# A change to a kernel

A Trainium2 kernel in raw Bass. Each change is traced through the code before it is run; then its result is given, and at the end why.

## The inputs

From the reference program:

~~~python
D_MODEL = 1024
BATCH = 1
SEQ = 256
DEPTH = 1
HEAD_DIM = 64
DILATED_GROUPS = ((128, 1), (512, 4), (2048, 16))
N_DIL = len(DILATED_GROUPS)
HEADS_PER_GROUP = 8
N_ATTN_HEADS = N_DIL * HEADS_PER_GROUP
ATTN_WIDTH = N_ATTN_HEADS * HEAD_DIM
ATTN_OUT_WIDTH = HEADS_PER_GROUP * HEAD_DIM
ATTN_BLOCK = 128
N_REL_BUCKETS = 32
REL_MAX_DISTANCE = 2048
D_INNER = 2 * D_MODEL
SSM_HEAD_DIM = 64
N_SSM_HEADS = D_INNER // SSM_HEAD_DIM
N_SSM_GROUPS = 4
HEADS_PER_SSM_GROUP = N_SSM_HEADS // N_SSM_GROUPS
D_STATE = 128
CONV_WIDTH = 4
SSD_CHUNK = 128
XBC_WIDTH = D_INNER + 2 * N_SSM_GROUPS * D_STATE
N_BRANCHES = 2
D_FF = -(-8 * D_MODEL // (3 * 256)) * 256
IN_PROJ_WIDTH = 3 * ATTN_WIDTH + D_INNER + XBC_WIDTH + N_SSM_HEADS + N_BRANCHES * D_MODEL
EPS = 1e-6
DEPTH_2 = 4
GRID_W = 64
CTX_LEN = 256
N_MIXERS = 3
D_FF_2 = 4 * D_MODEL
GLA_HEADS = 4
GLA_KEY_DIM = D_MODEL // 2
GLA_VAL_DIM = D_MODEL
GLA_DK = GLA_KEY_DIM // GLA_HEADS
GLA_DV = GLA_VAL_DIM // GLA_HEADS
def setup_inputs(seed=0):
    out = dict(first_inputs(seed))
    for name, value in second_inputs(seed + 1).items():
        if name != "x":
            out[name + "_2"] = value
    return out
def setup_inputs(seed=0):
    import zlib
    import numpy as np
    out = dict(_drawn_inputs(seed))
    spreads = {}
    factors = {'norm1_w': 2.782,
     'conv_b': 3.427,
     'ssm_norm_w': 4.72,
     'norm2_w': 3.795,
     'g_norm_mix_2': 5.091,
     'g_norm_mlp_2': 3.401,
     'gla_b_g_2': 4.261,
     'gla_g_head_2': 8.0,
     'conv_b_pw1_2': 43.289,
     'conv_b_dw_2': 37.326,
     'conv_ln_g_2': 43.538,
     'conv_ln_b_2': 178.795,
     'conv_b_pw2_2': 64.0,
     'attn_g_q_2': 28.379,
     'attn_g_k_2': 25.991,
     'd_skip': 2.9}
    for name, (base, spread) in spreads.items():
        noise = np.random.default_rng([zlib.crc32(name.encode()), seed]).standard_normal(out[name].shape)
        drawn = base * np.exp(spread * noise) if base else spread * noise
        out[name] = __import__('jax').numpy.asarray(drawn.astype(out[name].dtype))
    for name, factor in factors.items():
        out[name] = (out[name] * factor).astype(out[name].dtype)
    return out
~~~

## The kernel

This version passes the check below. Parts that the changes do not touch are left out, as marked.

~~~python
from contextlib import ExitStack
import numpy as np
import concourse.bass as bass
from concourse import mybir
F32 = mybir.dt.float32
F32R = mybir.dt.float32r
ALU = mybir.AluOpType
ACT = mybir.ActivationFunctionType
AX = mybir.AxisListType
P = 128
D = 1024
KC = D // P
S = 256
T2 = 2 * S
# ... lines 15 to 21 left out
HD = 64
GROUP_HEADS = 8
DILATIONS = (1, 4, 16)
NG = len(DILATIONS)
# ... lines 26 to 39 left out
GH = 4
DV = 256
GCH = 64
# ... lines 43 to 53 left out
VEC, NVEC = layout([
# ... lines 55 to 59 left out
CST, NCST = layout([("ident", P), ("ones", P), ("tri", P), ("blocks", P), ("causal", GCH), ("anticausal", GCH),
# ... lines 61 to 107 left out
class Role:
    def __init__(self, eng, sems):
        self.eng, self.sems, self.n = eng, sems, {}
    def value(self, key):
        return self.n.get(key, 0)
    def next(self, name, k=1, key=None):
        key = key or "w " + name
        self.n[key] = self.n.get(key, 0) + k
        return self.sems[name], self.value(key)
    def made(self, name, k=1):
        self.n["m " + name] = self.n.get("m " + name, 0) + k
        return self.sems[name], k
    def answered(self, made, taken):
        return self.sems[taken], self.value("m " + made)
    def own(self, name):
        return self.sems[name], self.value("m " + name)
SEMS = (["raw_loaded%d" % i for i in range(RAW)] + [
    "first_loaded", "params_loaded", "tables_loaded", "x_loaded", "ctx_loaded", "first_summed", "rel_table", "rel_stored", "rel_loaded0", "rel_loaded1", "wg2_loaded",
    "rope_loaded", "result_ready", "stored",
    "cond_ready", "mod_ready", "mod_taken", "mod_rows", "mod_rows_taken", "hi_ready", "lo_ready", "chunk_ready", "chunk_taken", "part_ready", "part_hi", "part_lo",
    "dve_step", "act_step", "norm_input", "square_ready", "square_summed", "sum_ready", "stat_read", "rstd_ready",
    "gate_ready", "rel_rows", "cin_ready", "conv_ready", "xbc_ready",
    "scores_ready", "piece_ready", "fill_taken", "z_sig", "z_gated", "logits_taken", "neg_max", "exp_ready", "recip_ready", "probs_ready", "turned_ready",
    "turned_taken", "values_ready",
    "y_gated", "gates_used", "dt_abs", "dt_log", "dta_ready", "sums_ready", "xs_turned", "xs_taken", "b_turned", "b_taken",
    "toend_in", "toend_exp", "toend_ready", "state_ready", "state_taken", "cb_ready", "cb_taken",
    "spread_ready", "gap_ready", "decay_ready", "spread_exp", "mix_ready", "y_ready", "y_taken",
    "zg_ready", "z_ready", "zlog_ready", "cum_ready", "expb_ready", "gaps_ready", "kd_exp", "kd_ready",
# ... lines 136 to 142 stand in the diff
        u.extend((what, k) for k in range(n))
    run("q", 6)
    run("k", 6)
    run("v", 6)
# ... lines 147 to 218 left out
def place(nc, ctx):
    b = Buffers()
    def sb(stack, name, shape, dt=F32):
        return stack.enter_context(nc.sbuf_tensor(name, shape, dt))
    b.vec = sb(ctx, "vec", [P, NVEC])
    b.cst = sb(ctx, "cst", [P, NCST])
# ... lines 225 to 228 left out
    b.part = [sb(ctx, f"part{i}", [P, T2]) for i in range(4)]
# ... lines 230 to 234 left out
    b.sg = [sb(ctx, f"sg{i}", [P, T2]) for i in range(2)]
    b.small = sb(ctx, "small", [P, 64])
# ... lines 237 to 243 left out
            b.bias = [sb(st, "bias", [P, 2 * NG, S])[:], b.x[:, 0:2 * NG, S:T2]]
# ... lines 245 to 271 left out
    with ExitStack() as st:
# ... lines 273 to 278 left out
        two = lambda name, shape: [[sb(st, f"{name}{i}{j}", shape) for j in range(2)] for i in range(2)]
# ... lines 280 to 282 left out
        b.gs2 = [[b.sg[i][:, j * DV:(j + 1) * DV] for j in range(2)] for i in range(2)]
# ... lines 284 to 288 left out
        b.tapw = [sb(st, f"tapw{i}", [P, 4 * n, 32]) for i, n in enumerate(TAP_GROUPS)]
    with ExitStack() as st:
        b.rope = sb(st, "rope", [P, P + 2 * S])
        b.aqk = sb(st, "aqk", [P, 12, T2])
# ... lines 293 to 299 stand in the diff
PIECES = ((0, 2, 7, 0), (1, 0, 6, 0), (0, 0, 4, 0), (1, 1, 6, S), (0, 1, 4, S), (1, 2, 7, S))
# ... lines 301 to 309 stand in the diff
def chunks_of(n):
    return [j for j in range(2 * KC) if parts_by(n - 1) < 4 * (j + 1) <= parts_by(n)]
def gates_of(b, n):
    if n < 4:
        return b.x[:, 2 * n:2 * n + 2, S:T2]
    if n < 6:
        return b.sg[n - 4][:].rearrange("p (a t) -> p a t", t=S)
# ... lines 317 to 325 left out
        return [b.silu[:, KC - 1 - n, :] for n in range(5)]
    return [a[:] for a in b.part] + [b.rstd[:]]
def join_bank(k):
    return 4 if k < KC - 2 else k - (KC - 2)
# ... lines 330 to 335 stand in the diff
    sp.dma_start(b.x[:, :, 0:S], dram["x"][:, :, 0:S]).then_inc(R.sems["x_loaded"], 16)
    sp.dma_start(b.cst[:, o:o + w], dram["cst"][:, o:o + w]).then_inc(R.sems["first_loaded"], 16)
    sp.dma_start(b.vec[:, 0:KC], dram["vec"][:, 0:KC]).then_inc(R.sems["first_loaded"], 16)
    wall, ring = dram["wall"], dram["ring"]
    split, plain, at = places(ring)
    for pos in range(len(ring)):
# ... lines 342 to 349 left out
        if pos == 1:
            sp.dma_start(b.vec[:, KC:NVEC], dram["vec"][:, KC:NVEC]).then_inc(R.sems["params_loaded"], 16)
            sp.dma_start(b.cst[:, 0:o], dram["cst"][:, 0:o]).then_inc(R.sems["params_loaded"], 16)
            sp.dma_start(b.cst[:, o + w:NCST], dram["cst"][:, o + w:NCST]).then_inc(R.sems["params_loaded"], 16)
# ... lines 354 to 362 left out
def products(nc, b, R, pe, ring):
    mm = nc.tensor.matmul
    g = {"chunks": 0, "unit": 0, "norms": 0, "mods": 0}
    split, plain, at = places(ring)
    bank = b.bank
    cst = lambda name: b.cst[:, CST[name][0]:CST[name][0] + CST[name][1]]
    ident, ones, tri = cst("ident"), cst("ones"), cst("tri")
    def three(out, w, x, first, last):
        (wh, wl), (xh, xl) = w, x
        mm(out, wh, xh, start=first, stop=False)
        mm(out, wh, xl, start=False, stop=False)
        return mm(out, wl, xh, start=False, stop=last)
    def unit(x, t, kc=KC, k0=0, tokens_out=False, fresh=False, single=False,
# ... lines 376 to 378 left out
        for c in range(1 if single else 2):
# ... lines 380 to 389 left out
            else:
                tiles = t // P // 2
# ... lines 392 to 417 left out
        for _ in range(n):
# ... lines 419 to 450 left out
    def norm_sum(t, n=KC):
# ... lines 452 to 457 left out
        mm(bank[4][:, 0:t], ones, b.part[(n - 1) % 2][:, 0:t], start=False, stop=True).then_inc(*R.made("sum_ready"))
# ... lines 459 to 464 left out
    stage(6, b.xn1, S, fresh=True)
# ... lines 466 to 468 left out
    for gr in range(NG):
        last = mm(bank[(4, 6, 7)[gr]][0:GROUP_HEADS, 0:384], b.relb[:, gr * GROUP_HEADS:(gr + 1) * GROUP_HEADS],
                  b.rel[:, 0:384], start=True, stop=True)
    last.then_inc(*R.made("rel_rows"))
    stage(6, b.xn1, S)
    stage(6, b.xn1, S, tokens_out=True)
# ... lines 475 to 494 left out
        for _ in range(n):
            next(parts, None)
    def scores(n):
        j, qt = PAIRS[n]
        nk = P * (qt + 1)
        if n:
            pe.wait_ge(*R.next("logits_taken"))
        for odd, gr, o, col in PIECES:
            c, base = gr * 4 + j, HD * odd
            if (odd, gr) == (1, 2):
                pe.wait_ge(*R.own("piece_ready"))
            last = mm(bank[o][:, col:col + nk], b.qk[base:base + HD, c, qt * P:(qt + 1) * P],
                      b.qk[base:base + HD, 12 + c, 0:nk], start=True, stop=True)
# ... lines 508 to 511 left out
    def values(n):
        j, qt = PAIRS[n]
        pe.wait_ge(R.sems["turned_taken"], sum(len(turned_groups(q)) for _, q in PAIRS[:n + 1]))
        if qt == 0 and j:
            pe.wait_ge(R.sems["part_ready"], KC + j)
        tiles = [(gr, kt) for gr in range(NG) for kt in range(qt + 1)]
        for i, (gr, kt) in enumerate(tiles):
            for odd in range(2):
                base, col = HD * odd, (gr * GROUP_HEADS + 2 * j + odd) * HD
                last = mm(bank[5][base:base + HD, qt * P:(qt + 1) * P], b.v[:, kt, col:col + HD],
                          b.turned[:, odd * len(tiles) + i, :], start=(i == 0), stop=(i == len(tiles) - 1))
                if i == len(tiles) - 1:
                    last.then_inc(*R.made("values_ready"))
    def turn(n):
        j, qt = PAIRS[n]
        for group in turned_groups(qt):
            m = R.value("m turned_ready")
# ... lines 529 to 538 stand in the diff
    for n in range(len(PAIRS)):
        if n + 1 < len(PAIRS):
            scores(n + 1)
# ... lines 542 to 554 stand in the diff
    pe.wait_ge(R.sems["chunk_taken"], 2 * at["gates"])
    def turn_xs(n):
        ct, gr = n // SSM_G, n % SSM_G
        if n >= 2:
            pe.wait_ge(*R.next("xs_taken"))
        for c in range(4):
            last = nc.tensor.transpose(bank[4 + gr % 2][:, c * P:(c + 1) * P],
                                       b.xs[:, gr * 4 + c, ct * P:(ct + 1) * P], ident)
        last.then_inc(*R.made("xs_turned"))
    def cb(ct):
        for gr in range(SSM_G):
            last = mm(bank[4 * ct][:, gr * P:(gr + 1) * P], b.bc[:, gr, ct * P:(ct + 1) * P],
                      b.bc[:, SSM_G + gr, ct * P:(ct + 1) * P], start=True, stop=True)
        last.then_inc(*R.made("cb_ready"))
    def spread_sums(n):
        ct, quad = n // 8, n % 8
        for h in range(4):
            last = mm(bank[5 + n % 2][:, h * P:(h + 1) * P],
                      b.dt[:, 2, ct, quad * 4 + h:quad * 4 + h + 1].to_broadcast([P, P]), tri,
# ... lines 574 to 604 left out
        last = mm(bank[6][:, ct * 64 + 32:ct * 64 + 64], ones, b.dt[:, 2, ct, :], start=True, stop=True)
    last.then_inc(*R.made("sums_ready"))
    for gr in range(SSM_G):
        last = nc.tensor.transpose(bank[7][:, gr * P:(gr + 1) * P], b.bc[:, gr, 0:P], ident)
# ... lines 609 to 615 left out
    for gr in range(SSM_G):
# ... lines 617 to 638 left out
    stage(1, b.big, S, fresh=True)
    group_sum(3)
    stage(3, b.big, S)
    stage(4, b.big, S, k0=KC, fresh=True)
    stage(4, b.big, S, fresh=True)
    norm_sum(S)
    for p, n in enumerate((8, 8, 6)):
        stage(n, b.xn1, S, fresh=(p == 0))
        stage(4, b.big, S, kc=n, fresh=True)
# ... lines 648 to 683 left out
        stage(1, b.xn, T2, fresh=True, single=True)
        pe.wait_ge(R.sems["chunk_taken"], 2 * at[("gla_qk", i // 3)])
        stage(4, b.xn, T2, beside=first_gates)
        stage(4, b.xn, T2, tokens_out=True, beside=first_weights)
        for _ in slow_unit(b.xn, t):
# ... lines 689 to 750 left out
    def conv():
# ... lines 752 to 774 left out
        stage(8, b.xn, T2, fresh=True, between=join_before, beside=depthwise_before)
# ... lines 776 to 781 left out
        mm(bank[5][:, :], ones, b.dw[:, KC - 1, :], start=False, stop=True).then_inc(*R.made("mean_ready"))
# ... lines 783 to 788 left out
        stage(4, b.xn, T2, fresh=True)
    def attention():
        def head_sums(u):
            for n, c in enumerate(HEADS_OF_BLOCK[u]):
                pe.wait_ge(*R.next("head_squares"))
                if u:
                    pe.wait_ge(*R.next("qstat_read"))
                mm(bank[4 + n][:, :], cst("blocks"), b.part[n][:, :], start=True, stop=True) \
                    .then_inc(*R.made("heads_summed"))
        def rotate(u):
            if u == 0:
                pe.wait_ge(R.sems["rope_loaded"], 16)
            for n, c in enumerate(HEADS_OF_BLOCK[u]):
                pe.wait_ge(*R.next("qn_ready"))
                if u:
                    pe.wait_ge(*R.next("rot_taken"))
                mm(bank[6 + n][:, 0:S], b.rope[:, 0:P], b.aqk[:, c, 0:S], start=True, stop=True) \
                    .then_inc(*R.made("rot_ready"))
# ... lines 807 to 811 left out
        def scores(n):
            j, qt = PAIR_STEPS[n]
            keys = slice(0, T2) if qt < 2 else slice(S, T2)
            if n >= 2:
                pe.wait_ge(*R.next("exp_ready", 2))
            for odd in range(2):
                base = HD * odd
                mm(bank[SCORE_BANKS[n % 2][odd]][:, 0:keys.stop - keys.start],
                   b.aqk[base:base + HD, j, qt * P:(qt + 1) * P],
# ... lines 821 to 845 stand in the diff
        stage(1, b.xn, T2, tokens_out=True, beside=lambda k: heads_before(2))
        stage(4, b.xn, T2, beside=lambda k: heads_before(3 + k))
        pe.wait_ge(R.sems["chunk_taken"], 2 * at["att_out"])
        scores(0)
        head_sums(6)
        rotate(5)
        rotate(6)
        pe.wait_ge(*R.next("rot_taken", 2))
# ... lines 854 to 868 stand in the diff
        if i == LAYERS - 1:
            norm_sum(t)
            return
# ... lines 872 to 888 left out
def splits_and_functions(nc, b, R, act, ring):
    fn = nc.scalar.activation
    g = {"unit": 0, "taken": 0, "part": 0}
    blocks, plain, at = places(ring)
    bank = b.bank
    def tables():
        nc.scalar.preload_act_table_set("natural_log_exp_and_others")
    def split():
# ... lines 897 to 901 left out
        nc.scalar.copy(b.whi[u % SPL][:], b.raw[pos % RAW][:]).then_inc(*R.made("hi_ready"))
        g["unit"] += 1
    def part(dst, src=None, width=None, by_chunk=None):
        if by_chunk is None:
            act.wait_ge(*R.next("part_ready"))
        else:
            act.wait_ge(R.sems["chunk_taken"], by_chunk)
        src = b.part[g["part"] % 4][:, 0:width] if src is None else src
        nc.scalar.copy(dst, src).then_inc(*R.made("part_hi"))
        g["part"] += 1
    def chunk():
        act.wait_ge(*R.next("chunk_ready", 1, "evac"))
    def room():
        act.wait_ge(R.sems["chunk_taken"], R.value("evac") + (-2))
# ... lines 916 to 930 left out
    def squares(src, t, n=KC):
        act.wait_ge(*R.next("norm_input"))
        act.wait_ge(R.sems["part_lo"], R.value("m part_hi"))
        for c in range(n):
            square(c, src(c), t)
    def taken_squares(t):
        def body(k):
            for c in range(2):
                R.n["evac"] += 1
                act.wait_ge(R.sems["chunk_taken"], R.value("evac"))
# ... lines 941 to 946 left out
    def rstd_of(t, width):
        act.wait_ge(*R.next("sum_ready"))
        fn(b.rstd[:, 0:t], bank[4][:, 0:t], ACT.Ln, bias=b.small[:, 63:64], scale=1.0 / width) \
            .then_inc(*R.made("stat_read"))
        act.wait_ge(*R.own("stat_read"))
        fn(b.rstd[:, 0:t], b.rstd[:, 0:t], ACT.Exp, scale=-0.5).then_inc(*R.made("rstd_ready"))
# ... lines 953 to 968 left out
    cv = VEC["c"][0]
    fn(b.small[:, 0:16], b.vec[:, cv:cv + 16], ACT.Sigmoid).then_inc(*R.made("gate_ready"))
    stage(18)
# ... lines 972 to 977 stand in the diff
        split()
        act.wait_ge(*R.next("neg_max"))
# ... lines 980 to 998 stand in the diff
        if k < 8:
            if k >= 4:
                act.wait_ge(*R.next("z_gated"))
# ... lines 1002 to 1005 left out
        for c in range(2):
            n, w, bias = 2 * (k % 2) + c, VEC["conv_w"][0] + 4 * (2 * k + c) + 3, VEC["conv_b"][0] + 2 * k + c
            chunk()
            nc.scalar.copy(b.cin[n][:, 3:3 + S], bank_of(c)[:, 0:S])
            fn(b.cacc[n][:], bank_of(c)[:, 0:S], ACT.Identity, scale=b.vec[:, w:w + 1], bias=b.vec[:, bias:bias + 1]) \
# ... lines 1011 to 1013 left out
    def conv_gates(k):
        for c in range(2):
            act.wait_ge(*R.next("conv_ready"))
            fn(b.sg[c][:, (k % 2) * S:(k % 2 + 1) * S], b.cacc[2 * (k % 2) + c][:], ACT.Sigmoid) \
# ... lines 1018 to 1024 left out
    fn(b.dt[:, 7, 0, :], b.vec[:, al:al + SSM_HEADS], ACT.Exp).then_inc(*R.made("act_step"))
    ab = b.dt[:, 1, :, :]
    fn(ab, ab, ACT.Exp, scale=-1.0).then_inc(*R.made("act_step"))
    act.wait_ge(*R.own("act_step"))
    fn(ab, ab, ACT.Ln, bias=1.0).then_inc(*R.made("dt_log"))
    def gate_column(j):
        chunk()
        nc.scalar.copy(gates_of(b, j // 2)[:, j % 2, :], bank[2 + j % 2][:, 0:S]).then_inc(*R.made("fill_taken"))
        if j % 2 and j < 15:
            split()
    def decays_of(n):
# ... lines 1036 to 1039 left out
        for h in range(4):
            head = quad * 4 + h
            last = fn(b.gap[n % 2][:, h, :], bank[5 + n % 2][:, h * P:(h + 1) * P], ACT.Relu, scale=-1.0,
                      bias=b.dt[:, 4, ct, head:head + 1])
# ... lines 1044 to 1047 left out
        fn(b.gap[n % 2][:], b.gap[n % 2][:], ACT.Exp, scale=-1.0).then_inc(*R.made("decay_ready"))
# ... lines 1049 to 1053 left out
    def group_rstd(gr):
        r = b.rstd[:, (gr % 2) * S:(gr % 2 + 1) * S]
        act.wait_ge(*R.next("sum_ready"))
        fn(r, bank[7][:, 0:S], ACT.Ln, bias=b.small[:, 63:64], scale=4.0 / DI).then_inc(*R.made("stat_read"))
        act.wait_ge(*R.own("stat_read"))
        fn(r, r, ACT.Exp, scale=-0.5).then_inc(*R.made("rstd_ready"))
    def group_halves(gr):
        act.wait_ge(*R.next("part_ready", 4))
        nc.scalar.copy(b.big[0][:, 4 * gr:4 * gr + 4, :], b.xs[:, 4 * gr:4 * gr + 4, :]).then_inc(*R.made("part_hi", 4))
# ... lines 1063 to 1066 left out
    fn(b.dt[:, 6, 0, :], b.dt[:, 6, 0, :], ACT.Exp).then_inc(*R.made("toend_exp"))
# ... lines 1068 to 1101 left out
    for n in (8, 8, 6):
        def ffn(k):
            chunk()
            room()
            fn(b.sg[0][:, 0:S], bank_of(0)[:, 0:S], ACT.Sigmoid).then_inc(*R.made("gate_ready"))
# ... lines 1107 to 1111 left out
    def operand_parts(i, which, t):
        for c in range(KC):
            act.wait_ge(*R.next("part_ready"))
            p = b.part[g["part"] % 4]
            for s in range(t // S):
                o, sc, sh = s * S, 2 * (which * KC + c) + s, 2 * (3 * which * KC + c) + s
                fn(p[:, o:o + S], p[:, o:o + S], ACT.Identity, scale=b.modg[i % 2][:, sc:sc + 1],
                   bias=b.mod[i % 2][:, sh:sh + 1]).then_inc(*R.made("act_step"))
# ... lines 1120 to 1129 left out
    def gla(i, t):
# ... lines 1131 to 1150 left out
        def output_norm(h, half):
            act.wait_ge(*R.next("o_ready"))
            at = 4 * h + 2 * half
            for tt in range(2):
                fn(b.modrow[:], bank[6 + half][:, tt * DV:(tt + 1) * DV], ACT.Square,
                   accum_out=b.small[:, at + tt:at + tt + 1]).then_inc(*R.made("act_step"))
# ... lines 1157 to 1165 left out
        def gated_parts(c, n, waits):
            for fc in range(c, c + n):
                act.wait_ge(*R.next("ot_taken", waits if fc == c else 1))
                nc.scalar.copy(b.xn[0][:, fc, 0:t], b.silu[:, fc, 0:t]).then_inc(*R.made("part_hi"))
# ... lines 1170 to 1213 left out
    def conv():
        def glu(k):
# ... lines 1216 to 1221 left out
            fn(b.sg[0][:], bank_of(1)[:], ACT.Sigmoid, bias=b.vec[:, bg:bg + 1]).then_inc(*R.made("gate_ready"))
            if k:
                strips(k - 1)
        def strips(k):
            act.wait_ge(*R.next("strips_ready"))
            for r in range(4):
                nc.scalar.copy(b.strip[r][:], bank[4 + r][:]).then_inc(*R.made("strips_taken"))
# ... lines 1229 to 1237 left out
        fn(b.nmean[:], bank[5][:], ACT.Copy, scale=1.0 / D).then_inc(*R.made("mean_taken"))
        act.wait_ge(R.sems["part_lo"], R.value("m part_hi"))
# ... lines 1240 to 1246 left out
        for c in range(KC):
            act.wait_ge(*R.next("ln_ready"))
            if c >= 4:
                act.wait_ge(R.sems["part_lo"], R.value("m part_hi") + (-3))
            src = b.part[g["part"] % 4]
            fn(src[:], b.dw[:, c, :], ACT.Silu, bias=b.vec[:, VEC["ln_b"][0] + c:VEC["ln_b"][0] + c + 1]) \
                .then_inc(*R.made("act_step"))
            act.wait_ge(*R.own("act_step"))
            nc.scalar.copy(b.xn[0][:, c, :], src[:]).then_inc(*R.made("part_hi"))
            g["part"] += 1
        stage(4, taken_squares(T2))
    def attention():
        def head_rstd(u):
            for n, c in enumerate(HEADS_OF_BLOCK[u]):
                act.wait_ge(*R.next("heads_summed"))
                if u:
                    act.wait_ge(*R.next("qn_ready"))
                fn(b.sg[n][:], bank[4 + n][:], ACT.Ln, bias=b.small[:, 63:64], scale=1.0 / HD) \
                    .then_inc(*R.made("qstat_read"))
                act.wait_ge(*R.own("qstat_read"))
                fn(b.sg[n][:], b.sg[n][:], ACT.Exp, scale=-0.5).then_inc(*R.made("rstd_ready"))
        def head_squares(u):
            if u:
                head_rstd(u - 1)
            for n, c in enumerate(HEADS_OF_BLOCK[u]):
                R.n["evac"] += 1
                act.wait_ge(R.sems["chunk_taken"], R.value("evac"))
                fn(b.part[n][:], b.aqk[:, c, :], ACT.Square).then_inc(*R.made("head_squares"))
# ... lines 1275 to 1303 stand in the diff
    for i in range(LAYERS):
        t = S if i == LAYERS - 1 else T2
        if i == 0:
            act.wait_ge(R.sems["ctx_loaded"], 16)
# ... lines 1308 to 1319 left out
        def hidden(k):
            for c in range(2):
                chunk()
                room()
                fn(b.sg[c][:, 0:t], bank_of(c)[:, 0:t], ACT.Relu).then_inc(*R.made("gate_ready"))
            for c in range(2):
                n = R.value("evac") + (c - 1)
# ... lines 1327 to 1330 left out
def halves_and_mixes(nc, b, R, pool, ring, dram):
# ... lines 1332 to 1334 left out
    def part(hi, lo, src=None, width=None):
        pool.wait_ge(*R.next("part_hi"))
        src = b.part[g["part"] % 4][:, 0:width] if src is None else src
        tt(lo, src, hi, ALU.subtract).then_inc(*R.made("part_lo"))
        g["part"] += 1
# ... lines 1340 to 1360 left out
    for j in range(GROUP_HEADS // 2):
# ... lines 1362 to 1364 left out
        pool.dma_start(b.bias[j % 2], window).then_inc(R.sems[f"rel_loaded{j % 2}"], 16)
# ... lines 1366 to 1377 left out
    for i in range(LAYERS):
# ... lines 1379 to 1386 left out
        elif i % 3 == 1:
            for k in range(KC):
                n = 4 * TAP_GROUPS[k]
                o, w = CST["stripe"][0], VEC["dw_w"][0] + k * TAPS
                tt(b.tapw[k][:], b.cst[:, o:o + 32].unsqueeze(1).to_broadcast([P, n, 32]),
                   b.vec[:, w:w + n].unsqueeze(2).to_broadcast([P, n, 32]), ALU.mult).then_inc(*R.made("tapw_ready"))
# ... lines 1393 to 1409 left out
def vectors(nc, b, R, dve, ring):
    ttn, sct, stt, cp = nc.vector.tensor_tensor, nc.vector.tensor_scalar, nc.vector.scalar_tensor_tensor, \
# ... lines 1412 to 1414 left out
    bank = b.bank
# ... lines 1416 to 1420 left out
    def cst(name):
# ... lines 1422 to 1434 left out
    def part(width):
        if g["part"] >= 4:
            dve.wait_ge(*R.next("part_lo"))
        g["part"] += 1
        return b.part[(g["part"] - 1) % 4][:, 0:width]
# ... lines 1440 to 1446 left out
    def stage(n, body, last=False):
# ... lines 1448 to 1459 left out
    def take_rows(bank_of_rows):
# ... lines 1461 to 1464 left out
        cp(b.modrow[:], bank_of_rows[:, 0:UC]).then_inc(*R.made("mod_rows_taken"))
# ... lines 1466 to 1480 left out
    def take_to(buf, t, off=0, reverse=False, scale=None):
        def body(k):
            for c in range(2):
# ... lines 1484 to 1488 left out
                if scale is None:
                    cp(dst, src).then_inc(*R.made("chunk_taken"))
                else:
                    sct(dst, src, scale, None, ALU.mult).then_inc(*R.made("chunk_taken"))
        return body
    def x_ready():
        cp(b.small[:, 62:63], b.small[:, 63:64]).then_inc(*R.made("norm_input"))
    def settle():
        step(cp(b.small[:, 61:62], b.small[:, 63:64]))
    def norm1(name, dst=None):
        dve.wait_ge(*R.next("rstd_ready"))
        for c in range(KC):
            if name == "norm1" and c == 4:
                split()
            if dst is None:
                stt(part(S), b.x[:, c, 0:S], vec(name, c), b.rstd[:, 0:S], ALU.mult, ALU.mult) \
                    .then_inc(*R.made("part_ready"))
# ... lines 1506 to 1515 left out
    ttn(b.cond[:, :, 0:2], vec("c", 0, 16).rearrange("p (k s) -> p k s", s=2),
        b.small[:, 0:16].rearrange("p (k s) -> p k s", s=2), ALU.mult).then_inc(*R.made("cond_ready"))
    stage(6, take_to(b.qk, S, reverse=True))
    dve.wait_ge(*R.next("rel_rows"))
    for gr in range(NG):
        last = ttn(b.reltab[:, gr, :], bank[(4, 6, 7)[gr]][0:GROUP_HEADS, 0:384],
                   b.rel[0:GROUP_HEADS, 384 * (gr + 1):384 * (gr + 2)], ALU.add)
    last.then_inc(*R.made("rel_table"))
    stage(6, take_to(b.qk, S, off=12))
    def take_v(k):
        for c in range(2):
            chunk()
            dst = b.v[:, c, k * UC:(k + 1) * UC] if isinstance(k, int) else b.v[:, c, bass.ds(k * UC, UC)]
            cp(dst, bank_of(c)[:, 0:UC]).then_inc(*R.made("chunk_taken"))
    stage(6, take_v)
    def front(n):
        j, qt = PAIRS[n]
        nk, o, col = P * (qt + 1), P - P * qt, 2 * (n % 2)
        L, bias = b.logits[n % 2], b.bias[j % 2].rearrange("p (o g) k -> p o g k", o=2)
        dve.wait_ge(*R.next("scores_ready", 2))
        if qt == 0:
            dve.wait_ge(*R.next(f"rel_loaded{j % 2}", 16))
        for odd in range(2):
            stt(L[:, odd, 0:2, 0:nk], bank[4 + 2 * odd][:].rearrange("p (g k) -> p g k", g=2)[:, :, 0:nk], HD ** -0.5,
                bias[:, odd, 0:2, o:o + nk], ALU.mult, ALU.add).then_inc(*R.made("dve_step"))
        stt(L[:, :, 2, 0:nk], bank[7][:].rearrange("p (o k) -> p o k", o=2)[:, :, 0:nk], HD ** -0.5,
            bias[:, :, 2, o:o + nk], ALU.mult, ALU.add).then_inc(*R.made("logits_taken"))
        dve.wait_ge(*R.own("dve_step"))
        dve.wait_ge(*R.own("logits_taken"))
        for odd in range(2):
            nc.vector.tensor_reduce(b.small[:, 16 + col + odd:17 + col + odd], L[:, odd, :, 0:nk], AX.XY, ALU.max) \
                .then_inc(*R.made("dve_step"))
        dve.wait_ge(*R.own("dve_step"))
        sct(b.small[:, 20 + col:22 + col], b.small[:, 16 + col:18 + col], -1.0, None, ALU.mult) \
# ... lines 1550 to 1566 stand in the diff
        for group in turned_groups(qt):
            m = R.value("w turned_ready")
            dve.wait_ge(*R.next("turned_ready"))
            cp(b.turned[:, at_tile:at_tile + len(group), :],
               bank[m % 2][:, 0:len(group) * P].rearrange("p (a t) -> p a t", t=P)).then_inc(*R.made("turned_taken"))
            at_tile += len(group)
        if n >= 2 and qt == 0:
            pair(j - 1)
        g["taken"] += 1
    pair(GROUP_HEADS // 2 - 1)
    R.next("values_ready", 2 * len(PAIRS))
    R.n["w chunk_ready"] += 16
    dve.wait_ge(R.sems["fill_taken"], 16)
    cp(b.small[:, 62:63], b.small[:, 63:64]).then_inc(*R.made("chunk_taken", 16))
# ... lines 1581 to 1583 left out
    def conv4(k):
        for tap in range(3):
            for c in range(2):
# ... lines 1587 to 1590 left out
                elif tap == 1:
                    dve.wait_ge(R.sems["chunk_taken"], R.value("m chunk_taken") + (c - 1))
                else:
                    dve.wait_ge(R.sems["dve_step"], R.value("m dve_step") + (c - 1))
# ... lines 1595 to 1599 left out
    def conv_out(k):
# ... lines 1601 to 1604 left out
        if k < 8:
            dve.wait_ge(*R.next("z_sig"))
            z = b.z[:, 2 * k:2 * k + 2, :]
            ttn(z, z, b.part[k % 4][:].rearrange("p (a t) -> p a t", t=S), ALU.mult).then_inc(*R.made("z_gated"))
# ... lines 1609 to 1622 left out
        last = stt(b.dt[:, 2, ct, :], b.dt[:, 3, ct, :], -1.0, b.dt[:, 7, 0, :], ALU.mult, ALU.mult)
    last.then_inc(*R.made("dta_ready"))
    def take_xs(n):
        ct, gr = n // SSM_G, n % SSM_G
# ... lines 1627 to 1631 left out
    def cb(ct):
        dve.wait_ge(*R.next("cb_ready"))
        ttn(b.cbm[:], bank[4 * ct][:].rearrange("p (g t) -> p g t", g=4),
            cst("tri").unsqueeze(1).to_broadcast([P, 4, P]), ALU.mult).then_inc(*R.made("cb_taken"))
# ... lines 1636 to 1639 left out
        last = cp(b.dt[:, 4 + s, :, :], bank[6][:, 0:128].rearrange("p (c s h) -> p s c h", c=2, s=2)[:, s, :, :])
        step(last)
    ttn(b.dt[:, 6, 0, :], b.dt[:, 5, 0, :], b.dt[:, 4, 0, :], ALU.subtract).then_inc(*R.made("toend_in"))
    split()
    dve.wait_ge(*R.next("b_turned"))
    cp(b.bt[:].rearrange("p g t -> p (g t)"), bank[7][:]).then_inc(*R.made("b_taken"))
# ... lines 1646 to 1651 left out
    for gr in range(SSM_G):
# ... lines 1653 to 1657 left out
        cp(b.state1[:, gr, :], bank[4 + gr % 2][:]).then_inc(*R.made("state_taken"))
    split()
    def mix(n):
        ct, gr = n // 8, n % 8 // 2
        dve.wait_ge(*R.next("decay_ready"))
        last = ttn(b.gap[n % 2][:], b.gap[n % 2][:], b.cbm[:, gr:gr + 1, :].to_broadcast([P, 4, P]), ALU.mult)
# ... lines 1664 to 1667 left out
    def take_y(n):
# ... lines 1669 to 1677 left out
        ttn(y, y, b.z[:, 2 * quad:2 * quad + 2, ct * P:(ct + 1) * P], ALU.mult).then_inc(*R.made("y_gated"))
# ... lines 1679 to 1688 left out
        for _ in range(4):
# ... lines 1690 to 1711 left out
    for gr in (2, 3):
# ... lines 1713 to 1761 left out
    def norm_mod(i, which, t):
# ... lines 1763 to 1765 left out
        for _ in range(2 if ahead else 0):
# ... lines 1767 to 1772 left out
        first = g["part"]
# ... lines 1774 to 1792 left out
    def gla(i, t):
# ... lines 1794 to 1802 left out
        def sum_gates(h, d):
# ... lines 1804 to 1806 left out
            way = lambda a: a if d == 0 else a[:, ::-1]
# ... lines 1808 to 1840 left out
        def scale_output(h, half):
            dve.wait_ge(*R.next("osq_ready"))
            for tt in (2 * half, 2 * half + 1):
                col = 32 + 4 * h + tt
# ... lines 1845 to 1860 left out
        def qk(k):
            for c in range(2):
                chunk()
                ch = 2 * k + c
                scale = (D // 2 // GH) ** -0.5 if k < 2 else 1.0
# ... lines 1866 to 1936 left out
    def conv(i):
# ... lines 1938 to 1941 left out
        def glu(k):
# ... lines 1943 to 1947 left out
            stt(u, bank_of(0)[:].rearrange("p (s t) -> p s t", s=2), vec("pw1_b", k),
                b.sg[0][:].rearrange("p (s t) -> p s t", s=2), ALU.add, ALU.mult).then_inc(*R.made("chunk_taken", 2))
# ... lines 1950 to 1959 left out
        def own_taps(k):
# ... lines 1961 to 1966 left out
            ttn(b.dw[:, k, :], bank[join_bank(k)][:], b.dw[:, k, :], ALU.add).then_inc(*R.made("dw_ready"))
# ... lines 1968 to 1971 left out
        for c in range(KC):
            ttn(b.dw[:, c, :], b.dw[:, c, :], b.nmean[:], ALU.subtract).then_inc(*R.made("centred"))
        dve.wait_ge(*R.own("centred"))
        dve.wait_ge(*R.next("rstd_ready"))
        def second_half(c):
            dve.wait_ge(R.sems["part_hi"], first + c + 1)
            ttn(b.xn[1][:, c, :], b.part[(first + c) % 4][:], b.xn[0][:, c, :], ALU.subtract).then_inc(*R.made("part_lo"))
            in_place()
        first = g["part"]
# ... lines 1981 to 1995 left out
    def attention(i):
        cos, sin = b.rope[:, P:P + S], b.rope[:, P + S:P + 2 * S]
        def scale_heads(u):
            for n, c in enumerate(HEADS_OF_BLOCK[u]):
                dve.wait_ge(*R.next("rstd_ready"))
                stt(b.aqk[:, c, :], b.aqk[:, c, :], vec("g_q" if c < 8 else "g_k"), b.sg[n][:], ALU.mult,
                    ALU.mult).then_inc(*R.made("qn_ready"))
        def take_rotated(u):
            for n, c in enumerate(HEADS_OF_BLOCK[u]):
                dve.wait_ge(*R.next("rot_ready"))
                ttn(b.part[2][:, 0:S], bank[6 + n][:, 0:S], sin, ALU.mult).then_inc(*R.made("dve_step"))
                step(ttn(b.part[2][:, S:T2], b.aqk[:, c, 0:S], cos, ALU.mult))
                ttn(b.aqk[:, c, 0:S], b.part[2][:, 0:S], b.part[2][:, S:T2], ALU.add).then_inc(*R.made("rot_taken"))
                dve.wait_ge(*R.own("rot_taken"))
        def take_heads(u):
            for n, ch in enumerate(HEADS_OF_BLOCK[u]):
                chunk()
                cp(b.aqk[:, ch, :], bank_of(n)[:]).then_inc(*R.made("chunk_taken"))
            if not HEADS_OF_BLOCK[u]:
                for c in range(2):
                    chunk()
                    cp(b.av[:, 2 * c:2 * c + 2, :], bank_of(c)[:].rearrange("p (a n) -> p a n", a=2)) \
# ... lines 2018 to 2025 left out
        def maxima(n):
            nk = T2 if PAIR_STEPS[n][1] < 2 else S
            dve.wait_ge(*R.next("scores_ready", 2))
            col = 2 * (n % 2)
            for odd in range(2):
                nc.vector.tensor_reduce(b.small[:, 16 + col + odd:17 + col + odd],
                                        bank[SCORE_BANKS[n % 2][odd]][:, 0:nk], AX.X, ALU.max) \
                    .then_inc(*R.made("dve_step"))
# ... lines 2034 to 2054 stand in the diff
        maxima(0)
        take_rotated(5)
# ... lines 2057 to 2069 stand in the diff
        pair(KC - 1)
        stage(4, add_gated(i, 2, T2))
    for i in range(LAYERS):
        t = S if i == LAYERS - 1 else T2
# ... lines 2074 to 2081 left out
        def hidden(k):
            for c in range(2):
                chunk()
                dve.wait_ge(*R.next("gate_ready"))
                stt(part(t), bank_of(c)[:, 0:t], 0.0, b.sg[c][:, 0:t], ALU.max, ALU.mult) \
# ... lines 2087 to 2090 left out
    cp(b.small[:, 60:61], b.small[:, 63:64]).then_inc(*R.made("result_ready"))
def program(nc, x, vec, cst, rel, relb, wall, wg2, rope, out):
    ring = unit_plan()
    reltab = nc.dram_tensor("relative_offsets", [GROUP_HEADS, NG, 384], F32, kind="Internal").ap()
    dram = {"x": x, "vec": vec, "cst": cst, "rel": rel, "relb": relb, "wall": wall, "wg2": wg2, "rope": rope,
            "out": out, "reltab": reltab, "ring": ring}
    with ExitStack() as ctx:
        b = place(nc, ctx)
        sems = {n: ctx.enter_context(nc.semaphore(n)) for n in SEMS}
        block = ctx.enter_context(nc.Block())
        @block.sync
        def _(sp):
            loads(nc, b, dram, Role(nc.sync, sems), sp)
        @block.tensor
        def _(pe):
            products(nc, b, Role(nc.tensor, sems), pe, ring)
        @block.scalar
        def _(act):
            splits_and_functions(nc, b, Role(nc.scalar, sems), act, ring)
        @block.gpsimd
        def _(pool):
            halves_and_mixes(nc, b, Role(nc.gpsimd, sems), pool, ring, dram)
        @block.vector
        def _(dve):
            vectors(nc, b, Role(nc.vector, sems), dve, ring)
def lay_out(a):
# ... lines 2117 to 2221 left out
    cst, rel, rope = constants()
# ... lines 2223 to 2235 left out
~~~

## The check

Each version is built for the chip and then run in the instruction-level simulator with its race detector on. The run must end, and the outputs must be finite and agree with the reference within bounds. A version can fail by a data race, a semaphore race, a deadlock, NaN or inf, wrong values, a read of memory that it has not written, or a refusal by the build. The simulator fills memory that was never written with NaN and refuses most reads of bytes that still belong to an earlier tile. The race detector takes semaphore waits and drains, with what follows from them, as order. Queue order serves between TensorE's matmuls and transposes, except in the row-tile case below; on another engine it does not order a compute instruction's write after an earlier compute instruction's read, whatever the distance. It also counts as data races, when nothing orders them, two engines on one PSUM bank and 32-partition quadrant, reads included; two matmuls from different row tiles of one tiling mode into one bank and quadrant; and two Pool instructions in which different Q7 cores both read or both write the same 16 partitions, the cores being counted from each operand's start partition. A wait on an engine's compute instruction covers its earlier compute instructions. Most reads of SBUF or PSUM bytes last written under another tensor's name are refused, padding included.

## Change 1, to the kernel above

~~~diff
--- before.py
+++ after.py
@@ -136,7 +136,7 @@
     "kdt_ready", "kdt_taken", "att_ready", "att_taken", "s_ready", "s_taken", "o_ready", "o_taken", "osq_ready",
     "ot_ready", "ot_taken", "tapw_ready", "strips_ready", "strips_taken", "strips_joined",
     "dw_based", "dw_ready", "mean_summed", "mean_ready", "mean_taken", "centred", "ln_ready",
-    "diag_ready", "head_squares", "heads_summed", "qstat_read", "qn_ready", "rot_ready", "rot_taken"])
+    "norm_ready", "norm_copied", "head_squares", "heads_summed", "qstat_read", "qn_ready", "rot_ready", "rot_taken"])
 def unit_plan():
     u = []
     def run(what, n):
@@ -293,7 +293,6 @@
         b.av = sb(st, "av", [P, 4, UC])
         b.prob = [[sb(st, f"prob{i}{j}", [P, T2]) for j in range(2)] for i in range(2)]
         b.pt = [[sb(st, f"pt{i}{j}", [P, 4, P]) for j in range(2)] for i in range(2)]
-        b.diag = [[sb(st, f"diag{i}{j}", [P, P]) for j in range(2)] for i in range(2)]
     b.bank = [ctx.enter_context(nc.psum_tensor(f"bank{i}", [P, 512], F32)) for i in range(8)]
     return b
 PAIRS = [(j, qt) for j in range(GROUP_HEADS // 2) for qt in range(2)]
@@ -301,9 +300,11 @@
 def turned_groups(qt):
     tiles = [(odd, gr, kt) for odd in range(2) for gr in range(NG) for kt in range(qt + 1)]
     return [tiles[n:n + 4] for n in range(0, len(tiles), 4)]
-def diagonal_of(b, n, odd):
-    o = P * (2 * (n % 2) + odd)
-    return b.sg[0][:, o:o + P]
+def inverses_of(b, j, first, tiles):
+    o = first + 2 * tiles * (j % 2)
+    return b.small[:, o:o + 2 * tiles].rearrange("p (q o) -> p q o", o=2)
+def turns_of_first():
+    return sum(len(turned_groups(qt)) for _, qt in PAIRS)
 PREAMBLE_PARTS = 22
 def parts_by(n):
     return PREAMBLE_PARTS + (n + 1) * (8 * KC - PREAMBLE_PARTS) // 16
@@ -330,6 +331,15 @@
 HEADS_OF_BLOCK = ((8, 9), (10, 11), (), (0, 1), (2, 3), (4, 5), (6, 7))
 PAIR_STEPS = [(j, qt) for j in range(QH // 2) for qt in (0, 2, 1, 3)]
 SCORE_BANKS, TURNED_BANKS, VALUE_BANKS = ((0, 1), (6, 7)), (4, 5), (2, 3)
+def turns_by(n):
+    return 3 * ((n + 1) // 2) + 2 * ((n + 1) % 2)
+def turned_exps(b, n, odd):
+    return b.pt[0][odd][:, :, :] if n % 2 == 0 else b.pt[1][0][:, 2 * odd:2 * odd + 2, :]
+def normaliser_of(b):
+    return b.pt[1][1][:].rearrange("p a t -> p (a t)")
+def sums_of(b, j):
+    o = 48 * (j % 2)
+    return b.small[:, o:o + 8].rearrange("p (q o) -> p q o", o=2)
 def loads(nc, b, dram, R, sp):
     o, w = CST["ones"]
     assert VEC["norm1"] == (0, KC)
@@ -529,10 +539,19 @@
             if m >= 2:
                 pe.wait_ge(R.sems["turned_taken"], m - 1)
             for i, (odd, gr, kt) in enumerate(group):
-                pe.wait_ge(R.sems["diag_ready"], 2 * n + odd + 1)
-                last = mm(bank[m % 2][:, i * P:(i + 1) * P], b.logits[n % 2][:, odd, gr, kt * P:(kt + 1) * P],
-                          diagonal_of(b, n, odd), start=True, stop=True)
+                pe.wait_ge(R.sems["exp_ready"], 2 * n + odd + 1)
+                last = nc.tensor.transpose(bank[m % 2][:, i * P:(i + 1) * P],
+                                           b.logits[n % 2][:, odd, gr, kt * P:(kt + 1) * P], ident)
             last.then_inc(*R.made("turned_ready"))
+    def spread_inverses(out, inverses):
+        for qt in range(inverses.shape[1]):
+            for odd in range(2):
+                last = mm(out[odd * HD:(odd + 1) * HD, qt * P:(qt + 1) * P],
+                          inverses[:, qt, odd:odd + 1].to_broadcast([P, HD]), ident, start=True, stop=True)
+        last.then_inc(*R.made("norm_ready"))
+    def normaliser(j):
+        pe.wait_ge(R.sems["recip_ready"], 2 * j + 2)
+        spread_inverses(bank[5][:, S:T2], inverses_of(b, j, 32, 2))
     parts = beside(0)
     scores(0)
     go_on(parts, 2)
@@ -542,13 +561,16 @@
         go_on(parts, 3)
         if n:
             values(n - 1)
+            if n % 2 == 0:
+                normaliser(n // 2 - 1)
         go_on(parts, 2)
         turn(n)
         go_on(parts, 3)
     assert next(parts, None) is None
     values(len(PAIRS) - 1)
+    normaliser(GROUP_HEADS // 2 - 1)
     R.next("turned_taken", R.value("m turned_ready"))
-    R.next("diag_ready", 2 * len(PAIRS))
+    R.next("recip_ready", len(PAIRS))
     stage(4, b.ao, S, kc=4, fresh=True)
     stage(12, b.xn1, S)
     stage(1, b.xn1, S, tokens_out=True)
@@ -821,25 +843,33 @@
                    b.aqk[base:base + HD, 8 + j // 2, keys], start=True, stop=True).then_inc(*R.made("scores_ready"))
         def turn(n):
             tiles = 4 if PAIR_STEPS[n][1] < 2 else 2
+            if n:
+                pe.wait_ge(R.sems["turned_taken"], turned_before + turns_by(n - 1) - (tiles == 2))
             for odd in range(2):
-                pe.wait_ge(*R.next("diag_ready"))
-                if n:
-                    pe.wait_ge(*R.next("turned_taken"))
+                pe.wait_ge(R.sems["exp_ready"], exps_before + 2 * n + odd + 1)
+                if odd and n and n % 4 == 0:
+                    pe.wait_ge(R.sems["norm_copied"], norms_before + n // 4)
+                out = bank[TURNED_BANKS[odd if tiles == 4 else 0]]
+                o = odd * S if tiles == 2 else 0
                 for i in range(tiles):
-                    last = mm(bank[TURNED_BANKS[odd]][:, i * P:(i + 1) * P],
-                              b.prob[n % 2][odd][:, i * P:(i + 1) * P], b.diag[n % 2][odd][:], start=True, stop=True)
-                last.then_inc(*R.made("turned_ready"))
+                    last = nc.tensor.transpose(out[:, o + i * P:o + (i + 1) * P],
+                                               b.prob[n % 2][odd][:, i * P:(i + 1) * P], ident)
+                if odd or tiles == 4:
+                    last.then_inc(*R.made("turned_ready"))
+        def normaliser(j):
+            pe.wait_ge(R.sems["recip_ready"], recips_before + j + 1)
+            spread_inverses(bank[TURNED_BANKS[1]], inverses_of(b, j, 32, 4))
         def values(n):
             j, qt = PAIR_STEPS[n]
             tiles = range(4) if qt < 2 else range(2, 4)
-            pe.wait_ge(R.sems["turned_taken"], turned_before + 2 * (n + 1))
+            pe.wait_ge(R.sems["turned_taken"], turned_before + turns_by(n))
             if n % 4 == 0 and j >= 2:
                 pe.wait_ge(R.sems["part_lo"], parts_before + j - 1)
             for i, kt in enumerate(tiles):
                 for odd in range(2):
                     base = HD * odd
                     last = mm(bank[VALUE_BANKS[j % 2]][base:base + HD, qt * P:(qt + 1) * P],
-                              b.av[:, kt, (j // 2) * HD:(j // 2 + 1) * HD], b.pt[n % 2][odd][:, i, :],
+                              b.av[:, kt, (j // 2) * HD:(j // 2 + 1) * HD], turned_exps(b, n, odd)[:, i, :],
                               start=(i == 0), stop=(i == len(tiles) - 1))
             last.then_inc(*R.made("values_ready"))
         stage(2, b.xn, T2, fresh=True, beside=heads_before)
@@ -854,15 +884,16 @@
         scores(1)
         pe.wait_ge(*R.next("qstat_read", 2))
         turned_before, parts_before = R.value("w turned_taken"), R.value("w part_lo")
-        R.next("exp_ready", 2 * GROUP_HEADS)
+        recips_before, norms_before = R.value("w recip_ready"), GROUP_HEADS // 2
+        exps_before = R.next("exp_ready", 2 * GROUP_HEADS)[1]
         for n in range(len(PAIR_STEPS)):
             if n + 2 < len(PAIR_STEPS):
                 scores(n + 2)
             turn(n)
             if n:
                 values(n - 1)
-        R.next("turned_taken", 2)
-        R.next("exp_ready", 4)
+            if n % 4 == 3:
+                normaliser(n // 4)
         values(len(PAIR_STEPS) - 1)
         stage(4, b.xn, T2, fresh=True)
     def gap_sum(i, t, m):
@@ -972,6 +1003,9 @@
     def z_column(c):
         chunk()
         nc.scalar.copy(b.z[:, 2 * (g["taken"] - at["z"]) + c, :], bank[2 + c][:, 0:S]).then_inc(*R.made("fill_taken"))
+    def copy_normaliser():
+        act.wait_ge(*R.next("norm_ready"))
+        nc.scalar.copy(b.sg[0][:, 0:S], bank[5][:, S:T2]).then_inc(*R.made("norm_copied"))
     tables()
     for n, (j, qt) in enumerate(PAIRS):
         nk = P * (qt + 1)
@@ -980,19 +1014,17 @@
         for odd in range(2):
             col = 2 * (n % 2) + odd
             L = b.logits[n % 2][:, odd, :, 0:nk]
-            fn(L, L, ACT.Exp, bias=b.small[:, 20 + col:21 + col], accum_out=b.small[:, 24 + col:25 + col]) \
+            fn(L, L, ACT.Exp, bias=b.small[:, 20 + col:21 + col],
+               accum_out=b.small[:, 24 + col:25 + col]) \
                 .then_inc(*R.made("exp_ready"))
         z_column(0)
-        act.wait_ge(*R.next("recip_ready"))
-        o = CST["ident"][0]
-        for odd in range(2):
-            col = 28 + 2 * (n % 2) + odd
-            fn(diagonal_of(b, n, odd), b.cst[:, o:o + P], ACT.Copy, scale=b.small[:, col:col + 1]) \
-                .then_inc(*R.made("diag_ready"))
+        if n and qt == 0:
+            copy_normaliser()
         z_column(1)
         g["taken"] += 1
         if n >= 3 and n % 2:
             part(b.ao[0][:, n // 2 - 1, :], width=S)
+    copy_normaliser()
     part(b.ao[0][:, 3, :], width=S)
     stage(4)
     def conv_in(k):
@@ -1275,29 +1307,30 @@
             if not HEADS_OF_BLOCK[u]:
                 R.n["evac"] += 2
         def exponent(n):
-            nk = T2 if PAIR_STEPS[n][1] < 2 else S
+            j, qt = PAIR_STEPS[n]
+            nk = T2 if qt < 2 else S
             act.wait_ge(*R.next("neg_max"))
+            if n >= 2:
+                act.wait_ge(R.sems["turned_ready"], turns_of_first() + turns_by(n - 2))
             for odd in range(2):
                 col = 2 * (n % 2) + odd
                 fn(b.prob[n % 2][odd][:, 0:nk], bank[SCORE_BANKS[n % 2][odd]][:, 0:nk], ACT.Exp,
                    bias=b.small[:, 20 + col:21 + col], scale=HD ** -0.5,
-                   accum_out=b.small[:, 24 + col:25 + col]).then_inc(*R.made("exp_ready"))
-        def diagonal(n):
-            act.wait_ge(*R.next("recip_ready"))
-            o = CST["ident"][0]
-            for odd in range(2):
-                col = 28 + 2 * (n % 2) + odd
-                fn(b.diag[n % 2][odd][:], b.cst[:, o:o + P], ACT.Copy, scale=b.small[:, col:col + 1]) \
-                    .then_inc(*R.made("diag_ready"))
+                   accum_out=sums_of(b, j)[:, qt, odd:odd + 1]).then_inc(*R.made("exp_ready"))
+        def copy_normaliser():
+            act.wait_ge(*R.next("norm_ready"))
+            nc.scalar.copy(normaliser_of(b), bank[TURNED_BANKS[1]][:]).then_inc(*R.made("norm_copied"))
         stage(2, head_squares)
         stage(1, lambda k: head_squares(2))
         stage(4, lambda k: head_squares(3 + k))
         head_rstd(6)
         for n in range(len(PAIR_STEPS)):
             exponent(n)
-            diagonal(n)
+            if n and n % 4 == 0:
+                copy_normaliser()
             if n >= 5 and n % 4 == 1:
                 part(b.xn[0][:, n // 4 - 1, :], width=T2)
+        copy_normaliser()
         part(b.xn[0][:, KC - 1, :], width=T2)
         R.next("qn_ready", 2)
         stage(4, taken_squares(T2))
@@ -1550,17 +1583,19 @@
             .then_inc(*R.made("neg_max"))
     def pair(c):
         dve.wait_ge(R.sems["values_ready"], 4 * (c + 1))
-        cp(part(S).rearrange("p (a t) -> p a t", t=P),
-           bank[5][:, 0:S].rearrange("p (a t) -> p a t", t=P)[:, :, ::-1]).then_inc(*R.made("part_ready"))
+        dve.wait_ge(*R.next("norm_copied"))
+        way = lambda a: a.rearrange("p (a t) -> p a t", t=P)[:, :, ::-1]
+        ttn(part(S).rearrange("p (a t) -> p a t", t=P), way(bank[5][:, 0:S]), way(b.sg[0][:, 0:S]), ALU.mult) \
+            .then_inc(*R.made("part_ready"))
     front(0)
     for n, (j, qt) in enumerate(PAIRS):
         col = 2 * (n % 2)
-        dve.wait_ge(*R.next("exp_ready", 2))
-        nc.vector.reciprocal(b.small[:, 28 + col:30 + col], b.small[:, 24 + col:26 + col]) \
-            .then_inc(*R.made("recip_ready"))
         if n + 1 < len(PAIRS):
             front(n + 1)
         split()
+        dve.wait_ge(*R.next("exp_ready", 2))
+        nc.vector.reciprocal(inverses_of(b, j, 32, 2)[:, qt, :], b.small[:, 24 + col:26 + col]) \
+            .then_inc(*R.made("recip_ready"))
         if n:
             dve.wait_ge(R.sems["values_ready"], 2 * n)
         at_tile = 0
@@ -2034,21 +2069,19 @@
             dve.wait_ge(*R.own("dve_step"))
             sct(b.small[:, 20 + col:22 + col], b.small[:, 16 + col:18 + col], -(HD ** -0.5), None, ALU.mult) \
                 .then_inc(*R.made("neg_max"))
-        def inverse(n):
-            col = 2 * (n % 2)
-            dve.wait_ge(*R.next("exp_ready", 2))
-            nc.vector.reciprocal(b.small[:, 28 + col:30 + col], b.small[:, 24 + col:26 + col]) \
-                .then_inc(*R.made("recip_ready"))
+        def inverse(j):
+            dve.wait_ge(*R.next("exp_ready", 8))
+            nc.vector.reciprocal(inverses_of(b, j, 32, 4), sums_of(b, j)).then_inc(*R.made("recip_ready"))
         def take_turned(n):
             nt = 4 if PAIR_STEPS[n][1] < 2 else 2
-            for odd in range(2):
+            for odd in range(2 if nt == 4 else 1):
                 dve.wait_ge(*R.next("turned_ready"))
-                cp(b.pt[n % 2][odd][:, 0:nt, :],
-                   bank[TURNED_BANKS[odd]][:, 0:nt * P].rearrange("p (a t) -> p a t", t=P)) \
+                cp(b.pt[n % 2][odd][:, :, :], bank[TURNED_BANKS[odd]][:].rearrange("p (a t) -> p a t", t=P)) \
                     .then_inc(*R.made("turned_taken"))
         def pair(j):
             dve.wait_ge(*R.next("values_ready", 4))
-            cp(part(T2), bank[VALUE_BANKS[j % 2]][:]).then_inc(*R.made("part_ready"))
+            dve.wait_ge(*R.next("norm_copied"))
+            ttn(part(T2), bank[VALUE_BANKS[j % 2]][:], normaliser_of(b), ALU.mult).then_inc(*R.made("part_ready"))
         stage(2, take_heads)
         stage(1, lambda k: take_heads(2))
         stage(4, lambda k: take_heads(3 + k))
@@ -2057,13 +2090,12 @@
         scale_heads(6)
         take_rotated(6)
         for n in range(len(PAIR_STEPS)):
-            if n == 0:
-                inverse(0)
             if n + 1 < len(PAIR_STEPS):
                 maxima(n + 1)
             if n:
                 take_turned(n - 1)
-                inverse(n)
+            if n % 4 == 3:
+                inverse(n // 4)
             if n >= 5 and n % 4 == 1:
                 pair(n // 4 - 1)
         take_turned(len(PAIR_STEPS) - 1)
~~~

### Trace

1. Hunks in order.
- SEMS: `diag_ready` out, `norm_ready` and `norm_copied` in.
- place: the `diag` tiles go.
- Helpers: `inverses_of` (`small` columns from 32), `turns_of_first`, `turns_by`, `turned_exps` (`pt`), `normaliser_of` (`pt[1][1]`), `sums_of` (columns 0:8 or 48:56).
- products, first attention: transposes replace diagonal matmuls; `spread_inverses` writes `bank[5][:, S:T2]`.
- products, second attention: odd steps turn both heads into bank 4, and the normaliser goes to bank 5.
- ScalarE: the diagonals go; `copy_normaliser` writes `sg[0]`, later `pt[1][1]`; `exponent` gains a `turned_ready` wait.
- VectorE: the reciprocal moves after `front(n + 1)` and `split()`; `pair` multiplies; `inverse(j)` runs once per four steps; `take_turned` changes.

2. Arithmetic and shapes. `inverses[:, qt, odd:odd+1].to_broadcast([P, HD])` is a [128,64] stationary operand and `ident` is moving, so out[m,n] = inv[n], [64,128]. Values output has queries in columns and head dims in partitions 64*odd on, which matches. The first attention gives columns 256..511 of bank 5; the second gives 4*128 = 512. In `pair`, `way` flips both the bank and `sg[0]`, so each query keeps its own inverse. The new `ttn` has one PSUM input and one SBUF input, within the Trainium skill's PSUM page, which allows VectorE one PSUM tensor input. Every contraction uses 128 rows, so no pair of row tiles arises.

3. Is `ident` loaded before TensorE first reads it in `turn(0)`? It sits in `cst[:, 0:o]`, under `params_loaded`. ScalarE reads `vec` "c" from the same load group before its loop, and its old diagonal read of `ident` had no further wait inside the loop. TensorE waits for `exp_ready` 1, which follows. ScalarE's `params_loaded` wait itself is left out.

4. First attention counts. PAIRS has 8 entries and `recip_ready` rises by one per n. `normaliser(j)` waits for 2j+2, the reciprocal of n=2j+1. At PE n=2, `normaliser(0)` waits for 2; VectorE gives that in trip 1 after `exp_ready` 4, without PE trip 2. ScalarE trip 2 copies after z column 0, and `norm_ready` precedes `turn(2)` on PE. VectorE trip 2 ends in `pair(0)`, needing `values_ready` 4 and `norm_copied` 1. Last: `values(7)`, `normaliser(3)` at `recip_ready` 8, fourth copy, `pair(3)`. ScalarE copies at n=2,4,6 and once after the loop: four against four.

5. Bank 5 sharing, first attention. `values(2j)` is PE's next writer after `normaliser(j-1)`, and waits for `part_ready` KC+j, from `pair(j-1)`, which itself waited for `norm_copied`. ScalarE's read and VectorE's read are therefore ordered with each other and with PE. `start=True` in the normaliser clears bits of the bank, not data, and both value groups have ended by then.

6. Does moving the reciprocal expose `logits` or `small`? `front(n+1)` writes `logits[(n+1)%2]`, read by exp(n-1) and `turn(n-1)`. Trip n-1 waited for `exp_ready` and every `turned_ready` of n-1. Columns 16 and 20 of that parity were read by the negation and exp of n-1, covered by the same `exp_ready`. Columns 24.. are overwritten by exp(n+2), which needs `neg_max(n+2)`, issued on VectorE in trip n+1 after reciprocal(n); the wait covers it. Inverses of j land on those of j-2, whose PE reads precede `norm_copied`, taken in `pair(j-2)` at trip 2j-2. `sg[0]` is rewritten by copy j only after reciprocal(2j+1), later than `pair(j-1)` in trip 2j.

7. Could `split()`, now before the reciprocal, close a cycle? `turn(n)` now waits directly for exp(n), no longer for the diagonals made from the reciprocal of n, and ScalarE's z column 1 no longer waits directly for that reciprocal. The body of `split` is left out, but the chain that ran through reciprocal(n) and the diagonals is gone; `normaliser` at n wants only reciprocal(n-1).

8. Counts on entry to the second attention. `turned_groups` gives 2 and 3 groups, so 4*5 = 20 turns, equal to `turns_of_first()`. PE's `exps_before` = 16, `recips_before` = 8, `norms_before` = 4. Whether a left-out stage also raises `recip_ready` cannot be read from the page. `turns_by`: 2,3,5,6, matching two increments on even n and one on odd n.

9. Banks 4 and 5. Even n waits for all turns through n-1. Odd n waits for turns_by(n-1)-1: for n=1 that is 1, bank 4 taken; bank 5 may still be read, and n=1 writes only bank 4, columns 0..511. n=3: 5-1 = 4, right again. `normaliser(j)` in trip 4j+3 writes bank 5, last used by turn 4j+2; VectorE takes that before `inverse(j)`, so `recip_ready` closes it. Turn 4 writes bank 5 after `norm_copied` 5, and ScalarE makes its copy after exponent(4), in time. Middle trip 16 waits for 8, the fourth copy of this stage. The last `normaliser(7)` falls in n=31 and its copy after the loop, making eight.

10. `pt` and `prob`. Even steps use `pt[0][0]`, `pt[0][1]`; odd steps use all of `pt[1][0]`, heads at tiles 0..1 and 2..3. `take_turned(n+2)` overwrites after `turned_ready` of n+2, which PE issues after `values(n)`; the TensorE page of the Trainium skill has matmuls completing in program order. `pt[1][1]` has only the copy as writer: copy j follows `inverse(j)` in trip 4j+3, while `pair(j-1)` read it in trip 4j+1. `exponent(n)` waits for 20+turns_by(n-2) before reusing `prob[n%2]`: for n=2, 22, both turns of 0.

11. The removed per-step `exp_ready` wait on VectorE. `maxima(n+1)` rewrites columns 16.. and 20.. of step n-1. It waits for `scores(n+1)`, and PE issued those after `exp_ready` of n-1, which followed `neg_max(n-1)`. The order survives through PE. The same path covers the reduce over the negation's earlier read.

12. `small` columns. Sums are at 0..7 and 48..55, inverses at 32..47, statistics at 16..23, constants at 60..63: disjoint. Sums of j overwrite j-2: exponent(4j) needs `neg_max` from trip 4j-1, and `inverse(j-2)` was in trip 4j-5. Inverses of j overwrite j-2's after `pair(j-2)` in trip 4j-3. `inverse(j)` waits for 8 more exps, so all qt are written.

13. Cycle check at n=4k-1. VectorE needs scores(4k) (PE trip 4k-2), turn 4k-2 and exp 4k-1. That exp needs `neg_max` from VectorE trip 4k-2 and turn 4k-3. None depends on `normaliser(k-1)`. At the end, `pair(7)` needs `values(31)`, whose turn 31 was taken just before.

14. Weighing. No fault was found. The riskiest new access is the normaliser in bank 5 beside turned tiles, closed by `pe.wait_ge(R.sems["norm_copied"], norms_before + n // 4)` and the `recip_ready` wait. Residual doubt lies in left-out users of `small` or `recip_ready`. The forecast is a pass.

Verdict before the run: it passes the check (chance of passing: 88 in 100).

### Result

The version passed the check. It also gave the right result on a Trainium2 chip.

## Why change 1 passed

A near version failed with a data race:

~~~text
RaceCondition: Single-core race (core 0)
WRITE(prob00) without proper synchronization with prior op READ(prob00) which is PE instruction #11731, but this WRITE is only synchronized with PE instructions through #11729.
Prior Instruction I-13881 :  PE Matmult out=[dt.float32@bank4_set+128:[[512, 128], [1, 128]]] in=[dt.float32@cst_set:[[1186, 128], [1, 128]], dt.float32@prob00_set+128:[[512, 128], [1, 128]]] start_tensor_calc=True stop_tensor_calc=True is_transpose=True tile_size=(128, 128) tile_position=(0, 0) 
[cut]
~~~

From that version to this one:

~~~diff
--- before.py
+++ after.py
@@ -304,4 +304,6 @@
     o = first + 2 * tiles * (j % 2)
     return b.small[:, o:o + 2 * tiles].rearrange("p (q o) -> p q o", o=2)
+def turns_of_first():
+    return sum(len(turned_groups(qt)) for _, qt in PAIRS)
 PREAMBLE_PARTS = 22
 def parts_by(n):
@@ -1309,4 +1311,6 @@
             nk = T2 if qt < 2 else S
             act.wait_ge(*R.next("neg_max"))
+            if n >= 2:
+                act.wait_ge(R.sems["turned_ready"], turns_of_first() + turns_by(n - 2))
             for odd in range(2):
                 col = 2 * (n % 2) + odd
~~~

The place most easily broken is the reuse of the `prob` tiles in the second attention. On PE, `scores(n + 2)` comes before `turn(n)`, so `neg_max` for step n, which follows `scores_ready` for n, says nothing about the transposes of step n-2 that still read `prob[n % 2]`.

Before the change `diagonal(n-1)` waited for `recip_ready`, and VectorE ran `inverse(n-1)` only after `take_turned(n-2)`. That carried the order to ScalarE by accident. Change 1 cuts the reciprocal to one per four steps and removes this path. The added `act.wait_ge(R.sems["turned_ready"], turns_of_first() + turns_by(n - 2))` restores it: 20 + 2 = 22 at n=2, both groups of step 0.

The near version lacks exactly that wait. Its message names a write of `prob00` against a PE transpose reading `prob00` at +128 into bank 4 at +128, tile i=1 of an even step's first head. ScalarE was ordered only through #11729, and the read is #11731; #11729 is likely the last score matmul, with tile 0 between. The writer is likely the `ACT.Exp` of a later even step. The rule, a write after another engine's read needs a wait that covers the read, comes from the message and the stated check.

The trace in hindsight. The forecast was right. Step 10 decided it, with the value 22 at n=2, though it did not say which removed wait had given the order before, and step 14 ranked the bank 5 normaliser as riskier.
Step 2 is false as worded: "Every contraction uses 128 rows". `scores` contracts HD = 64 rows; the claim holds for the added matmuls and transposes.
Step 3 is false in "had no further wait inside the loop": the old diagonal read followed `act.wait_ge(*R.next("recip_ready"))`.
Steps 3, 7 and 8 rested partly on left-out lines (the load wait, `split`, other raisers of `recip_ready`). The pass settles those doubts for the simulator, and the reported correct chip run agrees.

To carry over. When a change removes or thins out a semaphore handshake, find which buffer reuses it ordered by the way, and check that a wait, new or surviving, covers the last reader of each, as `turned_ready` does here for `prob`.
